# Two-layer decoder trunk with mixed attention, dense and expert feed-forward blocks

A Trainium2 kernel in Tile, and a series of changes to it. Each change is traced through the code, then its result is given.

Each of two layers goes through `mixers` and then `feed_forward`, and each half opens its own phase pool of SBUF slots. Weight tiles are loaded by DMA into `raw`, and `split` turns most of them into a `hi` part on ScalarE and a `lo` part on VectorE, so that `mm3` can form a near-fp32 product from three TensorE matmuls. Split tiles rotate through the two slots of `hi` and `lo` in `sb` plus the `hi+` and `lo+` slots of the feed-forward phase, two more in layer 0 and one more in layer 1. Accumulators are one-bank PSUM tiles on the tags `c`, `d` and `e`. Tile orders accesses to a shared tile, while `follow` adds scheduling edges, and `in_order` uses it to chain the PE instructions of a block.

## The inputs

The reference program's inputs, by name, type and shape:

~~~text
x: float32 [1, 256, 1024]
p: float32 [2, 1, 256, 256]
norm_attn: float32 [2, 1024]
w_in: float32 [2, 1024, 3228]
w_out: float32 [2, 1024, 1024]
nsa_cmp_pos: float32 [2, 2, 32, 64]
nsa_cmp_w1: float32 [2, 2, 2048, 256]
nsa_cmp_w2: float32 [2, 2, 256, 64]
nsa_qk_gain: float32 [2, 4, 64]
diff_qk_gain: float32 [2, 2, 32]
diff_lambda: float32 [2, 4, 32]
diff_norm: float32 [2, 64]
gla_w_gate2: float32 [2, 16, 128]
gla_b_gate: float32 [2, 128]
gla_norm: float32 [2, 64]
hgrn_lb_logits: float32 [2, 256]
hgrn_norm: float32 [2, 64]
norm_ffn: float32 [2, 1024]
ffn_w_gate: float32 [1, 1024, 3584]
ffn_w_up: float32 [1, 1024, 3584]
ffn_w_down: float32 [1, 3584, 1024]
moe_router: float32 [1, 1024, 8]
moe_w_gate: float32 [1, 8, 1024, 3584]
moe_w_up: float32 [1, 8, 1024, 3584]
moe_w_down: float32 [1, 8, 3584, 1024]
ple_norm: float32 [2, 1024]
ple_w_gate: float32 [2, 1024, 1024]
ple_w_proj: float32 [2, 256, 1024]
~~~

## The kernel

This version passes the check below. Parts that the changes do not touch are left out, as marked.

~~~python
import math
from bisect import bisect
from contextlib import ExitStack, contextmanager
import numpy as np
import concourse.bass as bass
import concourse.tile as tile
from concourse import mybir
from concourse._compat import with_exitstack
F32 = mybir.dt.float32
F32R = mybir.dt.float32r
BF16 = mybir.dt.bfloat16
U8 = mybir.dt.uint8
I32 = mybir.dt.int32
U32 = mybir.dt.uint32
AF = mybir.ActivationFunctionType
ALU = mybir.AluOpType
AX = mybir.AxisListType
P = 128
D = 1024
NK = D // P
DEPTH = 2
EPS = 1e-6
NEG = -1e30
N_EXP = 8
NB = 7
RAW = 2048
PAR = {}
# ... lines 28 to 32 left out
NPAR = _o
CF = {}
_o = 0
for _n, _w in (("ident", 128), ("esel", 3 * 10), ("rsel", 3 * 128), ("sel", 64), ("dup", 256), ("hm2", 2),
               ("hm4", 4), ("hm2m", 2), ("hm4m", 4), ("hm4s", 4), ("valid", 2), ("iota", 128), ("iota8", 8)):
    CF[_n] = slice(_o, _o + _w)
    _o += _w
NCF = _o
CB = {}
_o = 0
for _n, _w in (("ident", 128), ("causal", 128), ("cmp", 64), ("tri", 128), ("ones", 128), ("bd", 256)):
    CB[_n] = slice(_o, _o + _w)
    _o += _w
NCB = _o
TURNS = (((0, 0), (0, 1), (0, 2), (0, 3), (1, 0), (1, 1), (1, 2), (1, 3)),
         ((0, 0), (0, 1), (0, 2), (1, 0), (1, 1), (1, 2), (0, 3), (1, 3)))
W = (50.0, 58.0, 34.0, 18.0)
LEVELS = (256, 128, 64, 32, 16, 8, 4, 2)
@with_exitstack
def decoder_trunk(ctx: ExitStack, tc: tile.TileContext, A, out, stop=None, tap=None):
    nc = tc.nc
    sb = ctx.enter_context(tc.tile_pool(name="sb", bufs=1))
    ps = ctx.enter_context(tc.tile_pool(name="ps", bufs=1, space=bass.MemoryType.PSUM))
    dr = ctx.enter_context(tc.tile_pool(name="dr", bufs=1, space=bass.MemoryType.DRAM))
    BUFS = {"raw": 3, "hi": 2, "lo": 2, "x": 2, "g": 1, "par": 1, "sm": 24, "sm2": 4, "d": 2, "c": 4, "e": 2}
    MIXER = {"A2": (4, 2048), "S1": (4, 1024), "A1": (2, 1024), "k2": (3, 2048), "ll": (2, 3168), "q": (5, 4096),
             "k1": (3, 1024), "S8": (4, 8192), "at": (6, 1024), "F1": (1, 1024), "Vt": (1, 7168), "mix": (1, 8192)}
    FFN = ({"S1": (14, 1024), "hi+": (2, 8192), "lo+": (2, 8192), "raw+": (5, 8192), "S8": (2, 8192),
            "S2": (4, 2048)},
           {"hi+": (1, 8192), "lo+": (1, 8192), "S8": (2, 8192), "raw+": (8, 8192), "S1": (4, 1024),
            "S2": (6, 2048)})
    count = [0]
    turn = {}
    phase = {}
    @contextmanager
    def phase_pool(name, bufs):
        with tc.tile_pool(name=name, bufs=1, reuse_waits="tile") as pool:
            for tag, (n, size) in bufs.items():
                count[0] += 1
                pool.tile([P, size // 4], F32, name=f"{tag}_{count[0]}", tag=tag, bufs=n)
            phase.update(pool=pool, bufs={tag: n for tag, (n, _) in bufs.items()})
            turn.update(hi=-1, lo=-1)
            yield
            phase.clear()
    def T(tag, shape, dt=F32, keep=False):
        count[0] += 1
        name = f"{tag}_{count[0]}"
        if phase and tag + "+" in phase["bufs"] and not keep:
            n = BUFS[tag] + phase["bufs"][tag + "+"]
            turn[tag] = (turn.get(tag, -1) + 1) % n
            if turn[tag] >= BUFS[tag]:
                return phase["pool"].tile(shape, dt, name=name, tag=tag + "+", bufs=n - BUFS[tag])
        if tag in BUFS:
            return sb.tile(shape, dt, name=name, tag=tag, bufs=BUFS[tag])
        return phase["pool"].tile(shape, dt, name=name, tag=tag, bufs=phase["bufs"][tag])
    def PS(tag, shape, dt=F32):
        count[0] += 1
        return ps.tile(shape, dt, name=f"p{tag}_{count[0]}", tag="p" + tag, bufs=BUFS[tag])
    V, S, G, PE = nc.vector, nc.scalar, nc.gpsimd, nc.tensor
    def f(ap):
        return ap.bitcast(F32)
    def act_copy(o, i, scale=1.0):
        return S.activation(o, i, AF.Copy, scale=scale)
    plan = []
    def plan_layer(i):
# ... lines 98 to 103 left out
        plan.extend(A["w_out"][i, t] for t in range(4))
        ends.append(len(plan))
        plan.extend((A["p"][i], A["ple_proj"][i]))
        if i == 0:
# ... lines 108 to 110 left out
            plan.extend((A["ffn_dn"][12], A["ffn_dn"][13]))
        else:
            gu = [(e, b) for e in range(N_EXP) for b in range(NB)]
            for n, (e, b) in enumerate(gu):
                plan.extend(A["moe_gu"][e, b, t] for t in range(4))
                if n:
# ... lines 117 to 119 left out
        plan.extend(A["ple_gate"][i, t] for t in range(4))
        ends.append(len(plan))
    ends = []
    for i in range(DEPTH):
        plan_layer(i)
    ring = []
    at = [0, 0]
    def load_next():
        if at[0] < len(plan):
            src = plan[at[0]]
            n = src.shape[1]
            t = T("raw", [P, RAW], keep=bisect(ends, at[0]) != bisect(ends, at[1]))
            nc.sync.dma_start(t[:, :n], src)
            ring.append(t[:, :n])
            at[0] += 1
    def pop():
        while at[0] < min(at[1] + BUFS["raw"] + phase["bufs"].get("raw+", 0) - 1, len(plan)) or at[0] <= at[1]:
            load_next()
        at[1] += 1
        return ring.pop(0)
    last = {}
    def split(x, o_hi, o_lo, note=True):
        a = act_copy(o_hi, x)
        b = V.tensor_tensor(o_lo, x, f(o_hi), op=ALU.subtract)
        if note:
            last.update(act=a, dve=b)
        return a, b
    ready = []
    fence = {}
    def ahead(n, parts=2):
        ready.extend([pop_split(parts) for _ in range(n)])
    def hold():
        fence.update(last)
    def follow(ins, before):
        tc.add_manual_dep(ins.ins, before.ins.name,
                          mybir.DependencyInfo(mybir.DependencyClass.NoSync, mybir.DependencyReason.DATA),
                          reason="order")
    def after(ins, eng):
        if eng in fence:
            follow(ins, fence[eng])
    @contextmanager
    def in_order():
        line.append(None)
        yield
        line.clear()
    line = []
    def pe(ins):
        if line:
            if line[0]:
                follow(ins, line[0])
            line[0] = ins
    def pop_split(parts=2):
        if ready:
            return ready.pop(0)
        r = pop()
        n = r.shape[1]
        hi, lo = T("hi", [P, RAW], F32R)[:, :n], T("lo", [P, RAW], F32R)[:, :n]
        for c in range(0, n, n // parts):
            cs = slice(c, c + n // parts)
            a, b = split(r[:, cs], hi[:, cs], lo[:, cs], False)
            after(a, "act")
            after(b, "dve")
        return hi, lo
    def mm3(o, lh, ll, rh, rl, start, stop):
        pe(PE.matmul(o, lh, rh, start=start, stop=False))
        pe(PE.matmul(o, lh, rl, start=False, stop=False))
        pe(PE.matmul(o, ll, rh, start=False, stop=stop))
    def mm(o, l, r, start=True, stop=True):
        pe(PE.matmul(o, l, r, start=start, stop=stop, skip_group_check=True))
    h = sb.tile([P, 2, D], F32, name="h")
    cf = sb.tile([P, NCF], F32, name="cf")
    nc.sync.dma_start(h[:, 0, :], A["x"][0])
    nc.sync.dma_start(cf[:, :P], A["const_f"][:, :P])
    one = sb.tile([P, 1], F32, name="one")
    V.memset(one, 1.0)
    ident = cf[:, CF["ident"]]
    def transpose(o, i):
        pe(PE.transpose(o, i, ident[:i.shape[0], :i.shape[0]]))
    mhalf = sb.tile([P, 8], F32, name="mhalf")
    V.memset(mhalf, -0.5)
    def rstd(ss, n, w):
        r = T("sm", [P, w])
        V.tensor_scalar(r[:n], ss[:n], EPS, None, op0=ALU.add)
        G.tensor_tensor(r[:n], r[:n], mhalf[:n, :w], op=ALU.pow)
        return r
    def gain_row(name, i):
        g = T("g", [P, D])
        src = A[name]
        nc.scalar.dma_start(g, bass.AP(tensor=src.tensor, offset=src.offset + i * D, ap=[[0, P], [1, D]]))
        return g
    def norm(g, cn, x, t):
        ss = T("sm", [P, 2])
        for q in range(2):
            cols = slice(q * 512, (q + 1) * 512)
            S.activation(cn[:, t, cols], h[:, t, cols], AF.Square, scale=1.0 / 32.0, accum_out=ss[:, q:q + 1])
        rs = T("sm", [P, 1])
        V.scalar_tensor_tensor(rs, ss[:, 0:1], EPS, ss[:, 1:2], op0=ALU.add, op1=ALU.add)
        G.tensor_tensor(rs, rs, mhalf[:, :1], op=ALU.pow)
        for q in range(2):
            cols = slice(q * 512, (q + 1) * 512)
            V.scalar_tensor_tensor(cn[:, t, cols], h[:, t, cols], rs, g[:, cols], op0=ALU.mult, op1=ALU.mult)
            transposed(cn, t, q, *x)
    def two():
        return T("x", [P, NK, 256], F32R), T("x", [P, NK, 256], F32R)
    def transposed(x, t, q, xh, xl):
        pt = PS("e", [P, 4, P])
        for c in range(4):
            transpose(pt[:, c, :], x[:, t, (4 * q + c) * P:(4 * q + c + 1) * P])
        split(pt, xh[:, 4 * q:4 * q + 4, t * P:(t + 1) * P], xl[:, 4 * q:4 * q + 4, t * P:(t + 1) * P])
    g_next = gain_row("norm_attn", 0)
    nc.sync.dma_start(h[:, 1, :], A["x"][1])
    cb = sb.tile([P, NCB], BF16, name="cb")
    msk = sb.tile([P, 7, 64], U8, name="msk")
    tcat = sb.tile([P, 9 * P], F32R, name="tcat")
    identb = cb[:, CB["ident"]]
    def late_consts():
        nc.scalar.dma_start(cf[:, P:], A["const_f"][:, P:])
        nc.scalar.dma_start(cb, A["const_b"])
        tf = T("S8", [P, 9 * P + 7 * 64])
        nc.scalar.dma_start(tf, A["const_t"])
        V.tensor_copy(tcat, tf[:, :9 * P])
        V.tensor_copy(msk.rearrange("p a b -> p (a b)"), tf[:, 9 * P:])
    def product_part(acc, q, xh, xl, w=None, ts=(0, 1)):
        wh, wl = [v.rearrange("p (k n) -> p k n", k=2) for v in w or pop_split()]
        for t in ts:
            for n in range(2):
                for kk in range(2):
                    k = 2 * q + kk
                    mm3(acc[t][n], xh[:, k, t * P:(t + 1) * P], xl[:, k, t * P:(t + 1) * P],
                        wh[:, kk, n * 512:(n + 1) * 512], wl[:, kk, n * 512:(n + 1) * 512],
                        k == 0, k == NK - 1)
                yield 1.3
    def now(stream):
        while True:
            try:
                next(stream)
            except StopIteration as e:
                return e.value
    def weave(*streams):
        left = {n: [g, 0.0, total] for n, (g, total) in enumerate(streams)}
        values = [None] * len(streams)
        while left:
            for n in sorted(left, key=lambda n: left[n][1] / left[n][2]):
# ... lines 263 to 268 left out
                if w:
                    left[n][1] += w
                    break
            else:
                raise RuntimeError("the streams wait for each other")
        return values
    def mixers(i, g_attn):
        lam_init = 0.8 - 0.6 * math.exp(-0.3 * i)
        par = T("par", [P, NPAR])
        if i == 0:
            load_next()
            load_next()
        nc.scalar.dma_start(par, A["params"][i])
        if i == 0:
            late_consts()
        cg = par[:, PAR["cg"]]
        cn = T("S8", [P, 2, D])
        xh, xl = two()
        ahead(2)
        for t in range(2):
            norm(g_attn, cn, (xh, xl), t)
        if i:
            follow(S.preload_act_table_set(ACT_SET), last["act"])
        Vt = T("Vt", [P, 2, 896])
        mix = T("mix", [P, 2, D])
        v_slc, v_win, d_v, g_v, r_i = 0, 64, 128, 384, 640
        dup = cf[:, CF["dup"]]
        def t_group():
            acc = [PS("d", [P, 424]) for _ in range(2)]
            for q in range(2):
                yield from t_part(acc, q, (0, 1))
            return acc
        def t_part(acc, q, ts, w=None):
            wh, wl = [v.rearrange("p (k n) -> p k n", k=4) for v in w or pop_split()]
            for kk in range(4):
                for t in ts:
                    k = 4 * q + kk
                    mm3(acc[t], xh[:, k, t * P:(t + 1) * P], xl[:, k, t * P:(t + 1) * P],
                        wh[:, kk, :], wl[:, kk, :], k == 0, k == NK - 1)
                yield 0.55 * len(ts)
        def c_pair():
            wh, wl = pop_split()
            wh = wh.rearrange("p (k n) -> p k n", k=NK)
            wl = wl.rearrange("p (k n) -> p k n", k=NK)
            o = PS("d", [P, 2, 256])
            for c in range(2):
                for k in range(NK):
                    mm3(o[:, c, :], wh[:, k, c * P:(c + 1) * P], wl[:, k, c * P:(c + 1) * P],
                        xh[:, k, :], xl[:, k, :], k == 0, k == NK - 1)
                    if k % 4 == 3:
                        yield 1.3
            return o
        gz = T("S8", [P, 2, 2, 396])
        z, ls = gz[:, 0], gz[:, 1]
        gl = T("sm2", [P, 2, 16])
        acc = [PS("d", [P, 424]) for _ in range(2)]
        w = [pop_split() for _ in range(2)]
        for t in range(2):
            for q in range(2):
                now(t_part(acc, q, (t,), w[q]))
            V.tensor_copy(gl[:, t, :], acc[t][:, 268:284])
            act_copy(z[:, t, :268], acc[t][:, :268])
            V.tensor_copy(Vt[:, t, :140], acc[t][:, 284:])
        nsg = T("sm", [P, 2, 4, 3])
        nsf = nsg.rearrange("p t h b -> p t (h b)")
        S.activation(nsf, z[:, :, 256:268], AF.Exp, scale=-1.0)
        V.tensor_scalar(nsf, nsf, 1.0, None, op0=ALU.add)
        V.reciprocal(nsf, nsf)
        esel, rsel = cf[:, CF["esel"]], cf[:10, CF["rsel"]]
        pst = PS("c", [P, 2, 10])
        o = now(c_pair())
        sq = T("S1", [P, 256])
        S.activation(sq, o[:, 0, :], AF.Square)
        sqs = [sq]
        kn = T("S1", [P, 256])
        V.tensor_scalar(kn, o[:, 0, :], cg[:, 1:2], None, op0=ALU.mult)
        kv = T("S1", [P, 256])
        act_copy(kv, o[:, 1, :])
        o = now(c_pair())
        sq = T("A2", [P, 2, 256])
        S.activation(sq, o, AF.Square)
# ... lines 350 to 354 left out
        V.tensor_scalar(dk, o, cg[:, 4:5], None, op0=ALU.mult)
        rk = T("sm2", [P, 2, 10])
        V.tensor_scalar(rk, pst, EPS, None, op0=ALU.add)
        G.tensor_tensor(rk, rk, mhalf[:, 0:1].unsqueeze(1).to_broadcast([P, 2, 10]), op=ALU.pow)
        pt = PS("c", [10, 256])
        for t in range(2):
            transpose(pt[:, t * P:(t + 1) * P], rk[:, t, :])
        rst = T("S1", [10, 256])
        V.tensor_copy(rst, pt)
        pr = PS("c", [P, 256])
# ... lines 365 to 374 left out
        V.tensor_tensor(dk, dk, pr, op=ALU.mult)
        hm2, hm4 = cf[:, CF["hm2"]], cf[:, CF["hm4"]]
        mgn, mgd = T("sm", [P, 2]), T("sm", [P, 4])
        V.tensor_scalar(mgn, hm2, cg[:, 0:1], None, op0=ALU.mult)
        V.tensor_scalar(mgd, hm4, cg[:, 3:4], None, op0=ALU.mult)
        def spread(dst, src, m, n):
            V.tensor_tensor(dst, src.unsqueeze(1).to_broadcast([P, n, 256]),
                            m.unsqueeze(2).to_broadcast([P, n, 256]), op=ALU.mult)
        def queries(n, m, hm, scale, q):
# ... lines 384 to 386 left out
            for c in range(2):
                spread(q[c][:, c * n:(c + 1) * n, :] if n == 2 else q[c], o[:, c, :], m, n)
            pq = PS("c", [P, 2, 2 * n])
            for t in range(2):
                for c in range(2):
                    mm(pq[:, t, c * n:(c + 1) * n], sq[:, c, t * P:(t + 1) * P], hm)
            r = T("sm", [P, 2, 8])[:, :, :2 * n]
            V.tensor_scalar(r, pq, EPS, None, op0=ALU.add)
            G.tensor_tensor(r, r, mhalf[:, :2 * n].unsqueeze(1).to_broadcast([P, 2, 2 * n]), op=ALU.pow)
# ... lines 396 to 487 left out
        def finish(m, t, po):
            osl = mix[:, t, m * 256:(m + 1) * 256].rearrange("p (h d) -> p h d", d=64)
            s2 = T("F1", [P, 4, 64])
            S.activation(s2, po, AF.Square, scale=0.125)
            ss = T("sm", [P, 4])
            V.tensor_reduce(ss, s2, axis=AX.X, op=ALU.add)
            rs = rstd(ss, P, 4)
            if m == 1:
                V.tensor_tensor(osl, po, ngain.unsqueeze(1).to_broadcast([P, 4, 64]), op=ALU.mult)
            else:
                V.tensor_tensor(osl, po, osl, op=ALU.mult)
            V.tensor_tensor(osl, osl, rs.unsqueeze(2).to_broadcast([P, 4, 64]), op=ALU.mult)
        ngain = T("sm2", [P, 64])
        S.mul(ngain, par[:, PAR["dn"]], 1.0 - lam_init)
        def scores(qs, heads, t, ka):
            o = PS("c", [P, len(heads), (t + 1) * P])
            for a, hd in enumerate(heads):
                mm(o[:, a, :], qs[:, hd, t * P:(t + 1) * P], ka[:, :(t + 1) * P], True, False)
                mm(o[:, a, t * P:], identb, cb[:, CB["causal"]], False, True)
            return o
# ... lines 508 to 520 left out
        def turned(t, p, on_act):
            n = p.shape[1]
            pt = PS("c", [P, n, t + 1, P])
            for a in range(n):
                for kb in range(t + 1):
                    transpose(pt[:, a, kb, :], p[:, a, kb * P:(kb + 1) * P])
            s = T("A2", [P, n, t + 1, P])
            if on_act:
                act_copy(s, pt)
            else:
                V.tensor_copy(s, pt)
            return s
        def weighted(po, s, vof):
            for a in range(s.shape[1]):
                for kb in range(s.shape[2]):
                    mm(po[:, a, :], s[:, a, kb, :], vof(a, kb), kb == 0, kb == s.shape[2] - 1)
# ... lines 537 to 575 left out
        def differential(t, c, hs):
# ... lines 577 to 579 left out
            W = T("A1", [P, n, (t + 1) * P])
# ... lines 581 to 604 left out
        def halves(ap, B):
            return ap.rearrange("p (b s r) -> p b s r", s=2, r=B // 2)
        def decays(c):
            src = slice(268, 396) if c == 0 else slice((c - 1) * P, c * P)
            E = T("S8", [P, 8, 256])
# ... lines 610 to 629 left out
        def head_pair(E, q, d):
            Z = T("S8", [P, 2, 8, P])
# ... lines 632 to 638 left out
            for t in range(2):
                V.tensor_tensor(at_[t], ident.unsqueeze(1).to_broadcast([P, 2, P]),
                                d[:, t, :].unsqueeze(2).to_broadcast([P, 2, P]), op=ALU.mult)
                for ns in ((7, 6, 5, 4), (3, 2, 1)):
# ... lines 643 to 645 left out
                    for j, n in enumerate(ns):
                        B = LEVELS[n]
# ... lines 648 to 657 left out
        def linear_out(m, at4, vcol, ts=(0, 1)):
            for t in ts:
                po = PS("e", [P, 4, 64])
                for a in range(4):
                    at_ = at4[a // 2]
                    vs = slice(vcol + a * 64, vcol + a * 64 + 64)
                    if t:
                        mm(po[:, a, :], at_[2][:, a % 2, :], Vt[:, 0, vs], True, False)
                    mm(po[:, a, :], at_[t][:, a % 2, :], Vt[:, t, vs], t == 0, True)
                finish(m, t, po)
                yield 1.5
# ... lines 669 to 674 left out
        def dense():
# ... lines 676 to 694 left out
            V.tensor_copy(d0, pd0)
            done.add("r")
            acc = yield from t_group()
            for t in range(2):
                act_copy(Vt[:, t, 140:564], acc[t])
            done.add("T1")
            acc = yield from t_group()
            for t in range(2):
                act_copy(Vt[:, t, 564:640], acc[t][:, :76])
                act_copy(Vt[:, t, 640:732], acc[t][:, 332:])
                silu(mix[:, t, 512:768], acc[t][:, 76:332])
            gain(2, "gn")
            done.add("T2")
            acc = yield from t_group()
            for t in range(2):
                act_copy(Vt[:, t, 732:], acc[t][:, :164])
                silu(mix[:, t, 768:], acc[t][:, 164:420])
            gain(3, "rn")
            done.add("dense")
        def silu(o, x):
            S.activation(o, x, AF.Exp, scale=-1.0)
            G.tensor_scalar(o, o, 1.0, None, op0=ALU.add)
            V.reciprocal(o, o)
            V.tensor_tensor(o, o, x, op=ALU.mult)
        def gain(m, nm):
            sl = mix[:, :, m * 256:(m + 1) * 256].rearrange("p t (h d) -> p t h d", d=64)
            G.tensor_tensor(sl, sl, par[:, PAR[nm]].unsqueeze(1).unsqueeze(1).to_broadcast([P, 2, 4, 64]),
                            op=ALU.mult)
        def softmaxes():
# ... lines 724 to 729 left out
            for n in range(len(units) + 2):
                if n < len(units):
                    u = units[n]
                    if u[0] is differential:
                        yield from need("dq")
                        yield from need("T1")
                    going.append(u[0](*u[1:]))
                for w in sorted(going[max(0, n - 2):n + 1], key=going.index, reverse=True):
                    yield next(w)
            done.add("softmaxes")
        def linear():
            yield from need("g")
            E = yield from decays(0)
# ... lines 743 to 745 left out
            E = yield from decays(1)
            yield from need("T2")
            yield from linear_out(2, (a0, a1), g_v)
            done.add("gla")
            a0 = yield from head_pair(E, qr[:, 0:2, :], d0[:, :, 4:6])
            E = yield from decays(2)
            a1 = yield from head_pair(E, qr[:, 2:4, :], d0[:, :, 6:8])
            return a0, a1
        def need(what):
            while what not in done:
                yield 0
        mh, ml, oacc = [], [], []
        def turn_part(q, t):
            pt = PS("d", [P, 2, P])
            for c in range(2):
                transpose(pt[:, c, :], mix[:, t, (2 * q + c) * P:(2 * q + c + 1) * P])
            ks, tk = slice(2 * q, 2 * q + 2), slice(t * P, (t + 1) * P)
            split(pt, mh[0][:, ks, tk], ml[0][:, ks, tk])
        def project(q):
            for t in range(2):
                turn_part(q, t)
            return product_part(oacc, q, mh[0], ml[0])
        def outputs():
            yield from need("softmaxes")
            yield from need("dense")
            mh.append(T("x", [P, NK, 256], F32R))
            ml.append(T("x", [P, NK, 256], F32R))
            oacc.extend([PS("c", [P, 512]) for _ in range(2)] for _ in range(2))
            yield from project(0)
            yield from project(1)
            yield from need("gla")
            yield from project(2)
        g_ffn = gain_row("norm_ffn", i)
        _, _, (a0, a1), _ = weave((dense(), W[0]), (softmaxes(), W[1]), (linear(), W[2]), (outputs(), W[3]))
        w = pop_split()
        for t in range(2):
            now(linear_out(3, (a0, a1), r_i, (t,)))
            turn_part(3, t)
            now(product_part(oacc, 3, mh[0], ml[0], w, (t,)))
        if tap:
            tap(i, "mix", mix)
        return par, g_ffn, oacc
    def layer(i, g_attn):
        with phase_pool(f"mixers{i}", MIXER):
            given = mixers(i, g_attn)
        with phase_pool(f"ffn{i}", FFN[i]):
            return feed_forward(i, *given)
    def feed_forward(i, par, g_ffn, acc):
        ahead((4, 3)[i], 4)
        pTh, pTl = [v.rearrange("p (k n) -> p k n", k=2) for v in pop_split()]
        wh, wl = pop_split()
        wh = wh.rearrange("p (k n) -> p k n", k=2)
        wl = wl.rearrange("p (k n) -> p k n", k=2)
        cn, pp = T("S8", [P, 2, D]), T("S8", [P, 2, D])
        xh, xl = two()
        for t in range(2):
            add_to_h(acc, t)
            norm(g_ffn, cn, (xh, xl), t)
            for n in range(2):
                o = PS("d", [P, 512])
                for k in range(2):
                    mm3(o, pTh[:, k, t * P:(t + 1) * P], pTl[:, k, t * P:(t + 1) * P],
                        wh[:, k, n * 512:(n + 1) * 512], wl[:, k, n * 512:(n + 1) * 512], k == 0, k == 1)
                act_copy(pp[:, t, n * 512:(n + 1) * 512], o)
        hold()
        if tap:
            tap(i, "h1", h)
        g_ple = gain_row("ple_norm", i)
        if i == 0:
            acc = ffn(xh, xl)
        else:
            acc = None
            moe(cn, xh, xl, par)
        cn = T("S8", [P, 2, D])
        xh, xl = two()
        ahead((2, 1)[i])
        for t in range(2):
            if acc:
                add_to_h(acc, t)
            norm(g_ple, cn, (xh, xl), t)
            if t == 0:
                hold()
        if tap:
            tap(i, "h2", h)
        g_attn = gain_row("norm_attn", i + 1) if i + 1 < DEPTH else None
        acc = [[PS("c", [P, 512]) for _ in range(2)] for _ in range(2)]
        w = [pop_split() for _ in range(4)]
        with in_order():
            for t, q in TURNS[i]:
                now(product_part(acc, q, xh, xl, w[q], (t,)))
        for t in range(2):
            for n in range(2):
                cols = slice(n * 512, (n + 1) * 512)
                gs = T("S2", [P, 512])
                S.activation(gs, acc[t][n], AF.Sigmoid)
                V.tensor_tensor(gs, gs, pp[:, t, cols], op=ALU.mult)
                V.tensor_tensor(h[:, t, cols], h[:, t, cols], gs, op=ALU.add)
                if i + 1 == DEPTH:
                    nc.sync.dma_start(out[t][:, cols], h[:, t, cols])
        if tap:
            tap(i, "h3", h)
        return g_attn
    def add_to_h(acc, t):
        for n in range(2):
            hs = h[:, t, n * 512:(n + 1) * 512]
            V.tensor_tensor(hs, hs, acc[t][n], op=ALU.add)
    def lower_bound(par):
        l0, l1 = par[:, PAR["lb"]][:, :256], par[:, PAR["lb"]][:, 256:]
        m, p0, lb = (T("S1", [P, 256]) for _ in range(3))
        V.tensor_tensor(m, l0, l1, op=ALU.max)
        V.tensor_tensor(p0, l0, m, op=ALU.subtract)
# ... lines 857 to 860 left out
        V.reciprocal(m, m)
        V.tensor_tensor(p0, p0, m, op=ALU.mult)
        V.tensor_tensor(lb, lb, m, op=ALU.mult)
        V.tensor_tensor(lb, p0, lb, op=ALU.add)
        V.tensor_tensor(lb, lb, p0, op=ALU.subtract)
        return lb
    def ffn(xh, xl):
        acc = [[PS("c", [P, 512]) for _ in range(2)] for _ in range(2)]
        pend = []
        def down(n, turns=None):
            w = [[v.rearrange("p (k n) -> p k n", k=2) for v in pop_split()] for _ in range(n)]
            u = [pend.pop(0) for _ in range(2 * n)]
            for t, j in turns or [(t, j) for t in range(2) for j in range(2 * n)]:
                hh, hl = u[j]
                wh, wl = w[j // 2]
                for n in range(2):
                    mm3(acc[t][n], hh[:, t * P:(t + 1) * P], hl[:, t * P:(t + 1) * P],
                        wh[:, j % 2, n * 512:(n + 1) * 512], wl[:, j % 2, n * 512:(n + 1) * 512],
                        done[t] == 0, done[t] == 27)
                done[t] += 1
        done = [0, 0]
        def gate_up():
            wh, wl = pop_split()
            wh = wh.rearrange("p (g k n) -> p g k n", g=2, k=NK)
            wl = wl.rearrange("p (g k n) -> p g k n", g=2, k=NK)
            o = PS("d", [P, 2, 256])
            for g in range(2):
                for k in range(NK):
                    mm3(o[:, g, :], wh[:, g, k, :], wl[:, g, k, :], xh[:, k, :], xl[:, k, :],
                        k == 0, k == NK - 1)
            s = T("S1", [P, 256])
            S.activation(s, o[:, 0, :], AF.Silu)
            V.tensor_tensor(s, s, o[:, 1, :], op=ALU.mult)
            hh, hl = T("S1", [P, 256], F32R), T("S1", [P, 256], F32R)
            split(s, hh, hl)
            pend.append((hh, hl))
        for f2 in range(12):
            gate_up()
            gate_up()
            down(1)
        gate_up()
        gate_up()
        with in_order():
            gate_up()
            gate_up()
            down(2, ((0, 0), (0, 1), (0, 2), (1, 0), (0, 3), (1, 1), (1, 2), (1, 3)))
        return acc
    def moe(cn, xh, xl, par):
        r2 = T("S1", [P, NK, 16], F32R)
        rt = par[:, PAR["router"]].rearrange("p (k e) -> p k e", e=8)
        split(rt, r2[:, :, :8], r2[:, :, 8:])
        pr = PS("e", [16, 256])
        for k in range(NK):
            for n, x in enumerate((xh, xl)):
                mm(pr, r2[:, k, :], x[:, k, :], k + n == 0, k + n == NK)
        prs = T("S1", [16, 256])
        act_copy(prs, pr)
        pl = PS("e", [P, 2, 16])
        for t in range(2):
            transpose(pl[:, t, :], prs[:, t * P:(t + 1) * P])
        lg = sb.tile([P, 2, 8], F32, name="lg")
        pls = T("sm2", [P, 2, 8])
        V.tensor_copy(pls, pl[:, :, 8:])
        V.tensor_tensor(lg, pl[:, :, :8], pls, op=ALU.add)
        mx = sb.tile([P, 2, 8], F32, name="mx")
        ix = sb.tile([P, 2, 8], U32, name="ix")
        ixf = sb.tile([P, 2, 8], F32, name="ixf")
        wt = sb.tile([P, 2, 2], F32, name="wt")
        comb = sb.tile([P, 2, 8], F32, name="comb")
        oh = sb.tile([P, 2, 2, 8], F32, name="oh")
        pos = sb.tile([P, 2, 8], F32, name="pos")
        iota8 = cf[:, CF["iota8"]]
        for t in range(2):
            V.max(mx[:, t, :], lg[:, t, :])
# ... lines 935 to 938 left out
        ohb = sb.tile([P, 2, 8], BF16, name="ohb")
        V.tensor_tensor(ohb, oh[:, :, 0, :], oh[:, :, 1, :], op=ALU.add)
        pp = PS("e", [P, 3, 8])
        tri, ones = cb[:, CB["tri"]], cb[:, CB["ones"]]
        mm(pp[:, 0, :], tri, ohb[:, 0, :])
        mm(pp[:, 1, :], ones, ohb[:, 0, :], True, False)
        mm(pp[:, 1, :], tri, ohb[:, 1, :], False, True)
        mm(pp[:, 2, :], ones, ohb[:, 0, :], True, False)
        mm(pp[:, 2, :], ones, ohb[:, 1, :], False, True)
        V.scalar_tensor_tensor(pos, pp[:, :2, :], 1.0, ohb, op0=ALU.add, op1=ALU.mult)
        V.tensor_scalar(pos, pos, -1.0, None, op0=ALU.add)
        most = sb.tile([P, 1], F32, name="most")
        V.tensor_reduce(most, pp[:, 2, :], axis=AX.X, op=ALU.max)
        over = sb.tile([P, 1], I32, name="over")
        V.tensor_scalar(over, most, float(P), None, op0=ALU.is_gt)
        iota = cf[:, CF["iota"]]
        def weights():
            V.tensor_tensor(wt[:, :, 1], mx[:, :, 1], mx[:, :, 0], op=ALU.subtract)
            S.activation(wt[:, :, 1], wt[:, :, 1], AF.Exp)
            V.tensor_scalar(wt[:, :, 0], wt[:, :, 1], 1.0, None, op0=ALU.add)
            V.reciprocal(wt[:, :, 0], wt[:, :, 0])
            V.tensor_tensor(wt[:, :, 1], wt[:, :, 1], wt[:, :, 0], op=ALU.mult)
            for t in range(2):
                V.tensor_scalar(comb[:, t, :], oh[:, t, 0, :], wt[:, t, 0:1], None, op0=ALU.mult)
                V.scalar_tensor_tensor(comb[:, t, :], oh[:, t, 1, :], wt[:, t, 1:2], comb[:, t, :],
                                       op0=ALU.mult, op1=ALU.add)
        sel, xg = {}, {}
        def gather(e):
            s = T("S1", [P, 2, P])
            for t in range(2):
                V.tensor_scalar(s[:, t, :], iota, pos[:, t, e:e + 1], None, op0=ALU.is_equal)
            gx = T("x", [P, 2, NK, P], F32R)
            gh, gl = gx[:, 0], gx[:, 1]
            for q in range(2):
# ... lines 973 to 980 left out
            for t in range(2):
                transpose(o[:, t, :], s[:, t, :])
            st = T("S1", [P, 2, P], F32R)
            act_copy(st, o)
            sel[e] = st
        hid, acc = {}, {}
        def gate_up(e, b):
            gh, gl = xg[e]
            o = [PS("c", [P, 512]) for _ in range(2)]
            for g in range(2):
                for q in range(2):
                    wh, wl = pop_split(1 if (e, b) > (0, 0) else 2)
                    wh = wh.rearrange("p (k n) -> p k n", k=4)
                    wl = wl.rearrange("p (k n) -> p k n", k=4)
                    for kk in range(4):
                        k = 4 * q + kk
                        mm3(o[g], gh[:, k, :], gl[:, k, :], wh[:, kk, :], wl[:, kk, :],
                            k == 0, k == NK - 1)
            s = T("S2", [P, 512])
            S.activation(s, o[0], AF.Silu)
            V.tensor_tensor(s, s, o[1], op=ALU.mult)
            hid[e, b] = s
        def down(e, b):
            s = hid.pop((e, b))
            pt = PS("e", [P, 4, P])
            for c in range(4):
                transpose(pt[:, c, :], s[:, c * P:(c + 1) * P])
            hh, hl = T("S2", [P, 4, P], F32R), T("S2", [P, 4, P], F32R)
            split(pt, hh, hl)
            if b == 0:
                acc[e] = [PS("d", [P, 512]) for _ in range(2)]
            for q in range(2):
                wh, wl = pop_split(1 if (e, b) > (0, 0) else 2)
                wh = wh.rearrange("p (k n) -> p k n", k=2)
                wl = wl.rearrange("p (k n) -> p k n", k=2)
                for kk in range(2):
                    c = 2 * q + kk
                    for n in range(2):
                        mm3(acc[e][n], hh[:, c, :], hl[:, c, :], wh[:, kk, n * 512:(n + 1) * 512],
                            wl[:, kk, n * 512:(n + 1) * 512], b == 0 and c == 0, b == NB - 1 and c == 3)
            if b == NB - 1:
                scatter(e)
# ... lines 1023 to 1050 left out
    def spill(cn, pos, comb, over):
        iota = cf[:, CF["iota"]]
        rv = nc.values_load(over[0:1, 0:1], min_val=0, max_val=1)
        with tc.If(rv > 0):
            pd = dr.tile([N_EXP, P, 4], F32, name="slots")
            pk = sb.tile([P, N_EXP, 4], F32, name="pk")
# ... lines 1057 to 1115 left out
    ACT_SET = "natural_log_exp_and_others"
# ... lines 1117 to 1120 left out
T_COLS = ((2460, 2716), (640, 652), (1932, 1948), (448, 512), (576, 640), (1164, 1420), (1676, 1932),
          (1948, 2204), (2716, 2972), (2972, 3228))
C_COLS = ((384, 448), (512, 576), (256, 320), (320, 384), (908, 1164), (0, 256), (652, 908), (1548, 1676),
# ... lines 1124 to 1170 left out
    def seg(B, tok):
        t = np.zeros((P, P), np.float32)
        for i in range(P):
            g = tok + i
            mid = g // B * B + B // 2
            lo, up = (mid, g) if g >= mid else (g + 1, mid - 1)
            for s in range(max(lo - tok, 0), min(up - tok, P - 1) + 1):
                t[s, i] = 1.0
        return t
    tc_ = np.stack([seg(256, 0)] + [seg(B, 0) for B in LEVELS[1:]] + [seg(256, P)], 1)
    return cf, cb.astype(ml_dtypes.bfloat16), np.concatenate([tc_.reshape(P, -1), m.reshape(P, -1)], 1)
def _layout(x, p, norm_attn, w_in, w_out, nsa_cmp_pos, nsa_cmp_w1, nsa_cmp_w2, nsa_qk_gain, diff_qk_gain,
# ... lines 1183 to 1185 left out
    L = DEPTH
# ... lines 1187 to 1197 left out
    def pairs(w):
        s = w.shape[:-2]
        return c(np.moveaxis(w.reshape(*s, w.shape[-2] // 256, 2, P, D), -3, -2).reshape(*s, -1, P, RAW))
# ... lines 1201 to 1234 left out
def kernel(**inputs):
# ... lines 1236 to 1240 left out
    for name, a in ins.items():
        arrays[f"in_{name}_dram"] = a
        args[name] = nc.dram_tensor(f"in_{name}_dram", a.shape, mybir.dt.from_np(a.dtype),
                                    kind="ExternalInput").ap()
    out = nc.dram_tensor("out_0_dram", (2, P, D), F32, kind="ExternalOutput").ap()
# ... lines 1246 to 1250 left out
~~~

## The check

Each version is built for the chip and then run in the instruction-level simulator with its race detector on. The run must end, and the outputs must be finite and agree with the reference within bounds. A version can fail by a data race (a PSUM bank conflict among them), a semaphore race, a deadlock, NaN or inf, wrong values, a read of memory that it has not written, or a refusal by the build. The simulator fills memory that was never written with NaN and refuses most reads of bytes that still belong to an earlier tile. Tile gives a tile its slot at its first write; tiles of one tag take their slots in the order in which the code first writes them, while other ready work may be reordered; a deadlock over slots is found when the kernel is built.

## Change 1, to the kernel above

~~~diff
--- before.py
+++ after.py
@@ -831,8 +831,8 @@
         acc = [[PS("c", [P, 512]) for _ in range(2)] for _ in range(2)]
         w = [pop_split() for _ in range(4)]
         with in_order():
-            for t, q in TURNS[i]:
-                now(product_part(acc, q, xh, xl, w[q], (t,)))
+            for q in range(8):
+                now(product_part(acc, q % 4, xh, xl, w[q % 4], (q // 4,)))
         for t in range(2):
             for n in range(2):
                 cols = slice(n * 512, (n + 1) * 512)
~~~

The change replaces the TURNS order of the last projection by one that runs all four parts for token block 0 and then all four for block 1, in both layers. Two things are to be checked: whether each acc[t][n] receives its start matmul first and its stop matmul last, and whether in layer 1 the fourth split gets hi and lo slots before the ordered matmuls that read it.

With `q // 4` as the block and `q % 4` as the part, each `acc[t][n]` meets `k` = 0 to 7 in ascending order. That is 24 matmuls, start on the first and stop on the last, so the accumulation is right.

In `ffn1` `hi` has two slots and `hi+` one, and `turn` counts modulo 3 from -1. Before the projection the phase splits `p`, `ple_proj` and, for 56 blocks, four tiles in `gate_up` and two in `down`: 338 in all. So `w[0]` has turn 2, in `hi+`; `w[1]` and `w[2]` take the `hi` slots; `w[3]` has turn 2 again.

`in_order` chains 96 matmuls, twelve per part. Part (0, 3), matmuls 37 to 48, reads `w[3]`; part (1, 0), matmuls 49 to 60, is the last reader of `w[0]`. The copy that first writes the `hi` of `w[3]` waits for the one `hi+` slot. That slot is released after matmul 60, which follows matmul 37 in the chain, and matmul 37 waits for the copy. The circle is closed. Layer 0 has four slots and escapes it.

Verdict: it deadlocks.

Result: the version deadlocked.

~~~text
DeadlockException: Deadlock detected!
Tile hi_2789_14640 (needed by I-14642, InstActivation from kernel.py::95) is waiting for a slot of tag 'hi+' of pool 'ffn1' (bufs=1); all of that tag's slots are held by hi_2771_14574.
If the tiles on a line above must be live at the same time, raise bufs= for their tag or give some of them another tag.
  line 1246, in kernel: with tile.TileContext(nc, schedule_with_timeline_sim=True) as tc:
~~~

## Change 2, to the kernel above

~~~diff
--- before.py
+++ after.py
@@ -867,17 +867,17 @@
     def ffn(xh, xl):
         acc = [[PS("c", [P, 512]) for _ in range(2)] for _ in range(2)]
         pend = []
-        def down(n, turns=None):
+        def down(n):
             w = [[v.rearrange("p (k n) -> p k n", k=2) for v in pop_split()] for _ in range(n)]
             u = [pend.pop(0) for _ in range(2 * n)]
-            for t, j in turns or [(t, j) for t in range(2) for j in range(2 * n)]:
-                hh, hl = u[j]
-                wh, wl = w[j // 2]
-                for n in range(2):
-                    mm3(acc[t][n], hh[:, t * P:(t + 1) * P], hl[:, t * P:(t + 1) * P],
-                        wh[:, j % 2, n * 512:(n + 1) * 512], wl[:, j % 2, n * 512:(n + 1) * 512],
-                        done[t] == 0, done[t] == 27)
-                done[t] += 1
+            for t in range(2):
+                for j, (hh, hl) in enumerate(u):
+                    wh, wl = w[j // 2]
+                    for n in range(2):
+                        mm3(acc[t][n], hh[:, t * P:(t + 1) * P], hl[:, t * P:(t + 1) * P],
+                            wh[:, j % 2, n * 512:(n + 1) * 512], wl[:, j % 2, n * 512:(n + 1) * 512],
+                            done[t] == 0, done[t] == 27)
+                    done[t] += 1
         done = [0, 0]
         def gate_up():
             wh, wl = pop_split()
@@ -898,12 +898,9 @@
             gate_up()
             gate_up()
             down(1)
-        gate_up()
-        gate_up()
-        with in_order():
+        for _ in range(4):
             gate_up()
-            gate_up()
-            down(2, ((0, 0), (0, 1), (0, 2), (1, 0), (0, 3), (1, 1), (1, 2), (1, 3)))
+        down(2)
         return acc
     def moe(cn, xh, xl, par):
         r2 = T("S1", [P, NK, 16], F32R)
~~~

The change drops the explicit turns and the in_order block at the end of ffn, so four gate_up calls are followed by a plain down(2) that walks t, then j. Two things are to be checked: whether done[t] marks exactly the first and last matmul of each acc[t][n], and whether the S1, hi and lo slots cover the tiles pending when down(2) runs.

`down(1)` is called 12 times with two units each and `down(2)` once with four, so `done[t]` counts 0 to 27 for either `t`. It is raised after both `n`, so each `acc[t][n]` gets 28 `mm3` calls, with start in the first and stop in the third matmul of the last. The inner `for n in range(2)` rebinds the argument `n`, but `w` and `u` are already built. The flags mark exactly the first and last matmul.

A `gate_up` takes three `S1` tiles, so four calls take 12 of 14 slots, of which eight tiles stay in `pend`. Tiles of the preceding `down(1)` may still hold four slots; its matmuls read only those and its own split, so they complete and release them.

There are 38 splits before the last four `gate_up` calls. With four slots their turns are 2, 3, 0, 1, and the two of `down(2)` have 2 and 3. Each of these two reuses a slot whose last readers are among the 48 matmuls of one earlier `gate_up`, and no chain places these behind `down(2)`. The slots suffice.

Verdict: it passes the check.

Result: the version passed the check.

## Change 3, on top of change 2

~~~diff
--- before.py
+++ after.py
@@ -44,8 +44,7 @@
     CB[_n] = slice(_o, _o + _w)
     _o += _w
 NCB = _o
-TURNS = (((0, 0), (0, 1), (0, 2), (0, 3), (1, 0), (1, 1), (1, 2), (1, 3)),
-         ((0, 0), (0, 1), (0, 2), (1, 0), (1, 1), (1, 2), (0, 3), (1, 3)))
+QS = (((0, 1, 2, 3),), ((0, 1), (2, 3)))
 W = (50.0, 58.0, 34.0, 18.0)
 LEVELS = (256, 128, 64, 32, 16, 8, 4, 2)
 @with_exitstack
@@ -150,24 +149,11 @@
         ready.extend([pop_split(parts) for _ in range(n)])
     def hold():
         fence.update(last)
-    def follow(ins, before):
-        tc.add_manual_dep(ins.ins, before.ins.name,
-                          mybir.DependencyInfo(mybir.DependencyClass.NoSync, mybir.DependencyReason.DATA),
-                          reason="order")
     def after(ins, eng):
         if eng in fence:
-            follow(ins, fence[eng])
-    @contextmanager
-    def in_order():
-        line.append(None)
-        yield
-        line.clear()
-    line = []
-    def pe(ins):
-        if line:
-            if line[0]:
-                follow(ins, line[0])
-            line[0] = ins
+            tc.add_manual_dep(ins.ins, fence[eng].ins.name,
+                              mybir.DependencyInfo(mybir.DependencyClass.NoSync, mybir.DependencyReason.DATA),
+                              reason="order")
     def pop_split(parts=2):
         if ready:
             return ready.pop(0)
@@ -181,11 +167,11 @@
             after(b, "dve")
         return hi, lo
     def mm3(o, lh, ll, rh, rl, start, stop):
-        pe(PE.matmul(o, lh, rh, start=start, stop=False))
-        pe(PE.matmul(o, lh, rl, start=False, stop=False))
-        pe(PE.matmul(o, ll, rh, start=False, stop=stop))
+        PE.matmul(o, lh, rh, start=start, stop=False)
+        PE.matmul(o, lh, rl, start=False, stop=False)
+        PE.matmul(o, ll, rh, start=False, stop=stop)
     def mm(o, l, r, start=True, stop=True):
-        pe(PE.matmul(o, l, r, start=start, stop=stop, skip_group_check=True))
+        PE.matmul(o, l, r, start=start, stop=stop, skip_group_check=True)
     h = sb.tile([P, 2, D], F32, name="h")
     cf = sb.tile([P, NCF], F32, name="cf")
     nc.sync.dma_start(h[:, 0, :], A["x"][0])
@@ -194,7 +180,7 @@
     V.memset(one, 1.0)
     ident = cf[:, CF["ident"]]
     def transpose(o, i):
-        pe(PE.transpose(o, i, ident[:i.shape[0], :i.shape[0]]))
+        PE.transpose(o, i, ident[:i.shape[0], :i.shape[0]])
     mhalf = sb.tile([P, 8], F32, name="mhalf")
     V.memset(mhalf, -0.5)
     def rstd(ss, n, w):
@@ -242,8 +228,8 @@
     def product_part(acc, q, xh, xl, w=None, ts=(0, 1)):
         wh, wl = [v.rearrange("p (k n) -> p k n", k=2) for v in w or pop_split()]
         for t in ts:
-            for n in range(2):
-                for kk in range(2):
+            for kk in range(2):
+                for n in range(2):
                     k = 2 * q + kk
                     mm3(acc[t][n], xh[:, k, t * P:(t + 1) * P], xl[:, k, t * P:(t + 1) * P],
                         wh[:, kk, n * 512:(n + 1) * 512], wl[:, kk, n * 512:(n + 1) * 512],
@@ -287,8 +273,6 @@
         ahead(2)
         for t in range(2):
             norm(g_attn, cn, (xh, xl), t)
-        if i:
-            follow(S.preload_act_table_set(ACT_SET), last["act"])
         Vt = T("Vt", [P, 2, 896])
         mix = T("mix", [P, 2, D])
         v_slc, v_win, d_v, g_v, r_i = 0, 64, 128, 384, 640
@@ -818,7 +802,7 @@
             moe(cn, xh, xl, par)
         cn = T("S8", [P, 2, D])
         xh, xl = two()
-        ahead((2, 1)[i])
+        ahead(2)
         for t in range(2):
             if acc:
                 add_to_h(acc, t)
@@ -829,15 +813,16 @@
             tap(i, "h2", h)
         g_attn = gain_row("norm_attn", i + 1) if i + 1 < DEPTH else None
         acc = [[PS("c", [P, 512]) for _ in range(2)] for _ in range(2)]
-        w = [pop_split() for _ in range(4)]
-        with in_order():
-            for t, q in TURNS[i]:
-                now(product_part(acc, q, xh, xl, w[q], (t,)))
+        for qs in QS[i]:
+            w = [pop_split() for _ in qs]
+            for t in range(2):
+                for q, wq in zip(qs, w):
+                    now(product_part(acc, q, xh, xl, wq, (t,)))
         for t in range(2):
             for n in range(2):
                 cols = slice(n * 512, (n + 1) * 512)
                 gs = T("S2", [P, 512])
-                S.activation(gs, acc[t][n], AF.Sigmoid)
+                last = S.activation(gs, acc[t][n], AF.Sigmoid)
                 V.tensor_tensor(gs, gs, pp[:, t, cols], op=ALU.mult)
                 V.tensor_tensor(h[:, t, cols], h[:, t, cols], gs, op=ALU.add)
                 if i + 1 == DEPTH:
~~~

The change removes follow, in_order, pe and the table preload, groups the last projection by QS, swaps product_part's loops, calls ahead(2) in both layers and assigns last in feed_forward. Two things are to be checked: whether split and hold still use the outer dictionary last, and whether layer 1's hi and lo slots suffice for ahead(2) and the pairs of QS[1].

`split` calls `last.update(act=a, dve=b)` if `note` is set, and `hold` is `fence.update(last)`. Both are functions of `decoder_trunk`, whose `last = {}` they see. The new `last = S.activation(...)` makes the name local to `feed_forward`, and no line there reads it. The dictionary is untouched, so `after` still finds `act` and `dve` in `fence`.

In `ffn1`, 338 splits precede the projection, and with three slots `w[0]` to `w[3]` have turns 2, 0, 1, 2. `ahead(2)` therefore takes `hi+` and one `hi` slot. The third split takes the other `hi` slot. The fourth waits for `hi+`, whose last readers are among the 24 matmuls of part 0 for both `t`. They read nothing of the second pair, and `pe` no longer chains them, so the slot comes free. Layer 0 has four slots for four splits.

With `kk` outside `n`, each `acc[t][n]` still meets `k` ascending in its own bank. The dropped preload leaves no wrong table: the Trainium skill, "ScalarE: Activation LUTs", states that the back end puts a load before every activation that needs one.

Verdict: it passes the check.

Result: the version passed the check.

## Change 4, on top of change 3

~~~diff
--- before.py
+++ after.py
@@ -70,7 +70,7 @@
                 count[0] += 1
                 pool.tile([P, size // 4], F32, name=f"{tag}_{count[0]}", tag=tag, bufs=n)
             phase.update(pool=pool, bufs={tag: n for tag, (n, _) in bufs.items()})
-            turn.update(hi=-1, lo=-1)
+            turn.update(hi=0, lo=0)
             yield
             phase.clear()
     def T(tag, shape, dt=F32, keep=False):
@@ -81,7 +81,7 @@
             turn[tag] = (turn.get(tag, -1) + 1) % n
             if turn[tag] >= BUFS[tag]:
                 return phase["pool"].tile(shape, dt, name=name, tag=tag + "+", bufs=n - BUFS[tag])
-        if tag in BUFS:
+        if tag in BUFS and not (phase and tag in phase["bufs"]):
             return sb.tile(shape, dt, name=name, tag=tag, bufs=BUFS[tag])
         return phase["pool"].tile(shape, dt, name=name, tag=tag, bufs=phase["bufs"][tag])
     def PS(tag, shape, dt=F32):
@@ -827,6 +827,10 @@
                 V.tensor_tensor(h[:, t, cols], h[:, t, cols], gs, op=ALU.add)
                 if i + 1 == DEPTH:
                     nc.sync.dma_start(out[t][:, cols], h[:, t, cols])
+        if i + 1 < DEPTH:
+            p = S.preload_act_table_set(ACT_SET)
+            tc.add_manual_dep(p.ins, last.ins.name, mybir.DependencyInfo(mybir.DependencyClass.NoSync,
+                              mybir.DependencyReason.DATA), reason="table")
         if tap:
             tap(i, "h3", h)
         return g_attn
~~~

The change starts the hi and lo turns at 0, lets T prefer a phase pool's tag over BUFS, and preloads ACT_SET after layer 0's last Sigmoid. Two things are to be checked: whether the shifted turns let every hi and lo tile get its slot in both FFN phases, and whether each Sigmoid and each mixers activation runs with a table set that holds its function.

The first split of each feed-forward phase now has turn 1. In `ffn0` 2 + 36 + 6 = 44 splits precede the projection, so its four have turns 1, 2, 3, 0: two `hi` and two `hi+` tiles for two slots each. In `ffn1`, after 338 splits over three slots, they have turns 0, 1, 2, 0. `ahead(2)` fills both `hi` slots, the third takes `hi+`, and the fourth waits for a `hi` slot of the first pair. The readers of that pair need nothing of the second, so the slot is released; `lo` rotates alike. No PE chain is left to hold back the readers of an earlier split. No tag of `MIXER` or `FFN` is a key of `BUFS`, so the new clause in `T` selects as before.

Each Sigmoid is the first write of an `S2` tile, and tiles of one tag are first written in code order. `last` is thus the fourth Sigmoid, and the edge puts the preload behind it on ScalarE's FIFO queue. For the mixers, `ACT_SET` holds Exp, and the Trainium skill, "ScalarE: Activation LUTs", states that the back end places a load before any activation that needs one. Each function finds its table.

Verdict: it passes the check.

Result: the version passed the check.

## Change 5, to the kernel above

~~~diff
--- before.py
+++ after.py
@@ -44,8 +44,6 @@
     CB[_n] = slice(_o, _o + _w)
     _o += _w
 NCB = _o
-TURNS = (((0, 0), (0, 1), (0, 2), (0, 3), (1, 0), (1, 1), (1, 2), (1, 3)),
-         ((0, 0), (0, 1), (0, 2), (1, 0), (1, 1), (1, 2), (0, 3), (1, 3)))
 W = (50.0, 58.0, 34.0, 18.0)
 LEVELS = (256, 128, 64, 32, 16, 8, 4, 2)
 @with_exitstack
@@ -242,8 +240,8 @@
     def product_part(acc, q, xh, xl, w=None, ts=(0, 1)):
         wh, wl = [v.rearrange("p (k n) -> p k n", k=2) for v in w or pop_split()]
         for t in ts:
-            for n in range(2):
-                for kk in range(2):
+            for kk in range(2):
+                for n in range(2):
                     k = 2 * q + kk
                     mm3(acc[t][n], xh[:, k, t * P:(t + 1) * P], xl[:, k, t * P:(t + 1) * P],
                         wh[:, kk, n * 512:(n + 1) * 512], wl[:, kk, n * 512:(n + 1) * 512],
@@ -831,8 +829,8 @@
         acc = [[PS("c", [P, 512]) for _ in range(2)] for _ in range(2)]
         w = [pop_split() for _ in range(4)]
         with in_order():
-            for t, q in TURNS[i]:
-                now(product_part(acc, q, xh, xl, w[q], (t,)))
+            for q in range(8):
+                now(product_part(acc, q % 4, xh, xl, w[q % 4], (q // 4,)))
         for t in range(2):
             for n in range(2):
                 cols = slice(n * 512, (n + 1) * 512)
~~~

The change deletes TURNS, moves kk outside n in product_part, and runs the last projection in_order over all parts of token block 0, then block 1. Two things are to be checked: whether in layer 1 w[3] can take hi and lo slots before its first ordered matmul, and whether matmuls alternating between acc[t][0] and acc[t][1] keep each accumulation separate.

Layer 1's phase has two `hi` slots and one `hi+`, with `turn` modulo 3 from -1. `p`, `ple_proj` and six tiles for each of 56 blocks make 338 splits before the projection, so `w[0]` to `w[3]` have turns 2, 0, 1, 2. `w[0]` sits in the single `hi+` slot, `w[1]` and `w[2]` fill `hi`, and `w[3]` asks for `hi+` again.

Under `in_order`, `pe` lets each of 96 matmuls follow the one before. Part 3 of block 0 is matmuls 37 to 48 and part 0 of block 1 is 49 to 60, the last to read `w[0]`. The copy into the `hi` of `w[3]` needs `hi+`; `hi+` is held until matmul 60; matmul 60 stands behind matmul 37; matmul 37 reads what the copy would write. None of the four can go first, so the build deadlocks.

The alternation does no harm. `acc[t][0]` and `acc[t][1]` are separate 2 KiB tiles, and the Trainium skill, "PSUM — Partial Sum Buffer", limits a start's clearing to its own bank.

Verdict: it deadlocks.

Result: the version deadlocked.

~~~text
DeadlockException: Deadlock detected!
Tile hi_2789_14640 (needed by I-14642, InstActivation from kernel.py::93) is waiting for a slot of tag 'hi+' of pool 'ffn1' (bufs=1); all of that tag's slots are held by hi_2771_14574.
If the tiles on a line above must be live at the same time, raise bufs= for their tag or give some of them another tag.
  line 1244, in kernel: with tile.TileContext(nc, schedule_with_timeline_sim=True) as tc:
~~~
